# Transformer block: attention, pooled mixing, memory attention and gated feed-forward network

A Trainium2 kernel in Tile, and a series of changes to it. Each change is traced through the code, then its result is given.

The kernel splits operands into a high and a low F32R part, and `mm3` adds three matmuls per product into PSUM. In the memory-attention stage, 16 row tiles of 128 tokens are loaded into h1 tiles, `out_fox` adds two halves of the projected attention, `query` computes the row's scale and transposes it, and `mem_out` adds the memory result and stores the row to `h2d`. `in_order(EN.SP)` keeps the PE and SP streams in code order; the other engines are ordered by tracked reads and writes of each tile. Tiles of one tag share that tag's slots, and a new tile waits for the release of the tile that it replaces. `viewed` requests an F32R tile over the slot of an earlier F32 tile, so that `turned` can transpose its bytes on the PE, with `needs` naming the last writer.

## The inputs

The reference program's inputs, by name, type and shape:

~~~text
x: float32 [1, 2048, 1024]
mem: float32 [1, 256, 1024]
g_mix: float32 [1, 1024]
w_in: float32 [1, 1024, 2056]
b_forget: float32 [1, 8]
g_q_fox: float32 [1, 64]
g_k_fox: float32 [1, 64]
w_pool: float32 [1, 4, 128, 128]
pool_scale: float32 [1, 512]
w_out: float32 [1, 1024, 1024]
g_mem_q: float32 [1, 1024]
g_mem_kv: float32 [1, 1024]
w_mem_q: float32 [1, 1024, 512]
w_mem_kv: float32 [1, 1024, 1024]
g_q_mem: float32 [1, 128]
g_k_mem: float32 [1, 128]
w_mem_out: float32 [1, 512, 1024]
g_ffn: float32 [1, 1024]
w_gate_up: float32 [1, 1024, 5632]
w_down: float32 [1, 2816, 1024]
~~~

## The kernel

This version passes the check below. Parts that the changes do not touch are left out, as marked.

~~~python
from contextlib import ExitStack
import concourse.bass as bass
import concourse.tile as tile
from concourse import mybir
from concourse.masks import make_identity
from concourse._compat import with_exitstack
F32 = mybir.dt.float32
F32R = mybir.dt.float32r
AF = mybir.ActivationFunctionType
ALU = mybir.AluOpType
AX = mybir.AxisListType
PSUM = bass.MemoryType.PSUM
DRAM = bass.MemoryType.DRAM
P = 128
S = 2048
D = 1024
KD = D // P
NT = S // P
H = 8
DH = 64
FOXW = H * DH
POOLW = D - FOXW
NG = 4
MEM = 256
MH = 4
MW = MH * P
FF = 2816
NF = FF // P
EPS = 1e-6
BIG = 3.0e38
QKVF = 3 * FOXW + H
ZC = (0, 384, 768, 1152, QKVF)
WP = 1600
@with_exitstack
def block_kernel(ctx: ExitStack, tc: tile.TileContext, x, xT, memT, cols, rows, w_qkvf, w_p, w_pool, w_out,
                 w_mem_q, w_mem_kv, w_mem_out, w_gu, w_down, g_ffn_row, out):
    nc = tc.nc
    EN = mybir.EngineType
    in_order = lambda *more: tc.manual_schedule(engines={EN.PE, *more})
    act, dve, pool, pe, sp = nc.scalar, nc.vector, nc.gpsimd, nc.tensor, nc.sync
    def opened(stack, name, bufs=1, **kw):
        return stack.enter_context(tc.tile_pool(name=name, bufs=bufs, reuse_waits="tile", **kw))
    def f(ap):
        return ap.bitcast(F32)
    def turned(out, src):
        return pe.transpose(out.bitcast(F32R), src, identr[:])
    def needs(inst, *others):
        for o in others:
            tc.add_manual_dep(inst.ins, o.ins.name, mybir.DependencyInfo(mybir.DependencyClass.Sync, mybir.DependencyReason.DATA))
    def sub_hi(lo, src, hi, eng=None):
        (eng or dve).tensor_tensor(out=lo, in0=src, in1=f(hi), op=ALU.subtract)
    def mm3(ps, st, mv, first, last, goes_on=False):
        (sh, sl), (mh, ml) = st, mv
        pe.matmul(ps, lhsT=sh, rhs=mh, start=first, stop=False, skip_group_check=goes_on)
        pe.matmul(ps, lhsT=sh, rhs=ml, start=False, stop=False, skip_group_check=goes_on)
        pe.matmul(ps, lhsT=sl, rhs=mh, start=False, stop=last, skip_group_check=goes_on)
    def rsqrt(outp, ms, inv_n=None):
        if inv_n is not None:
            pool.tensor_scalar(out=ms, in0=ms, scalar1=inv_n, scalar2=EPS, op0=ALU.mult, op1=ALU.add)
        else:
            pool.tensor_scalar(out=ms, in0=ms, scalar1=EPS, scalar2=None, op0=ALU.add)
        n = ms.shape[-1]
        pool.tensor_tensor(out=outp, in0=ms, in1=mhalf[:, :n], op=ALU.pow)
    cst = opened(ctx, "cst")
    dr = opened(ctx, "dr", space=DRAM)
    colt = cst.tile([P, 32], F32, name="colt")
    sp.dma_start(colt[:], cols)
    rowt = cst.tile([P, 200], F32, name="rowt")
# ... lines 69 to 72 left out
    ident = cst.tile([P, P], F32, name="ident")
    make_identity(nc, ident[:])
    ones = cst.tile([P, P], F32, name="ones")
    pool.memset(ones[:], 1.0)
    gffn = cst.tile([P, KD], F32, name="gffn")
    mhalf = cst.tile([P, 16], F32, name="mhalf")
    pool.memset(mhalf[:], -0.5)
    gqs = rowt[:, :128].rearrange("p (a d) -> p a d", a=2)
    identr = cst.tile([P, P], F32R, name="identr")
    gqm = cst.tile([P, 1], F32, name="gqm")
    def more_constants():
        dve.tensor_copy(identr[:], ident[:])
        dve.tensor_scalar(out=gqf, in0=gqf, scalar1=-(DH ** -0.5), scalar2=None, op0=ALU.mult)
        dve.tensor_scalar(out=gqm[:], in0=gq_mem, scalar1=P ** -0.5, scalar2=None, op0=ALU.mult)
    rstd = cst.tile([P, NT], F32, name="rstd")
    qkT = [dr.tile([4, P, S], F32, name=f"qkT{n}") for n in range(2 * H // 4)]
    vd = dr.tile([H, P, NT, P], F32, name="vd")
    cd = dr.tile([P, P], F32, name="cd")
    ld = [dr.tile([P, 4], F32, name=f"ld{n}") for n in range(4 * H)]
    mkvd = dr.tile([4, P, 1024], F32, name="mkvd")
    catT = [dr.tile([FOXW, 512], F32, name=f"catT{n}") for n in range(4)]
    h1d = [dr.tile([P, D], F32, name=f"h1d{n}") for n in range(NT)]
    h2d = [dr.tile([P, D], F32, name=f"h2d{n}") for n in range(NT)]
    wod = [dr.tile([P, D], F32, name=f"wod{n}") for n in range(NG)]
    wqd = [dr.tile([2 * P, MW], F32, name=f"wqd{n}") for n in range(KD // 2)]
    xTk = xT.rearrange("(k p) t -> p k t", p=P)
    B = 256
    hps = ExitStack()
    hpa = opened(hps, "hpa")
    def slab(n, pl=None, dt=F32):
        n = ("qs", "kh", "kl", "cb")[n]
        return (pl or hpa).tile([P, S], dt, tag=n, name=n, bufs=1)
    xstack, lstack = ExitStack(), ExitStack()
    zp = opened(lstack, "zp")
    fl = zp.tile([P, H, NT], F32, name="fl")
    xp = opened(xstack, "xp", side="right")
    class Slots:
        def __init__(self, pl, shape, name, n):
            self.pl, self.shape, self.name = pl, shape, name
            self.free = list(range(n))
        def take(self, dt):
            n = self.free.pop(0)
            return n, self.pl.tile(self.shape, dt, tag=f"{self.name}{n}", name=f"{self.name}{n}", bufs=1)
    xsl = Slots(xp, [P, 2, B], "xl", 9)
    xlow = []
    def x_load(b, src=xTk, qs=range(4)):
        while len(xlow) > 4:
            xsl.free.append(xlow.pop(0))
# ... lines 121 to 126 left out
    def x_split(tiles, part=None, qs=range(4), join=True):
        for q in qs:
            n, raw = tiles[q]
            hi = xp.tile([P, 2, B], F32R, tag="xhi", name="xhi", bufs=8)
            act.copy(hi[:], raw[:])
            if part is not None:
                sq = xp.tile([P, 2, B], F32, tag="xsq", name="xsq", bufs=2)[:] if q else part
# ... lines 134 to 143 left out
    def x_part(tiles, k):
        return tuple(t_[:, k % 2] for t_ in tiles[k // 2])
    def x_parts(tiles):
        return tuple(zip(*(x_part(tiles, k) for k in range(KD))))
    def split_gain(hi, lo, raw, gain):
        act.activation(hi, raw, AF.Copy, scale=gain)
        dve.scalar_tensor_tensor(out=lo, in0=raw, scalar=gain, in1=f(hi), op0=ALU.mult, op1=ALU.subtract)
    def split(hi, lo, raw, gain=None, eng=None):
        if gain is None:
            act.copy(hi, raw)
            sub_hi(lo, raw, hi, eng)
        else:
            split_gain(hi, lo, raw, gain)
# ... lines 157 to 160 left out
    HIS = 16
    with ExitStack() as c0:
# ... lines 163 to 165 left out
        def token_sums(part, halves=1):
            ssp = tpp.tile([P, 2], F32, tag="ss", name="ss", bufs=1)
            for j in range(2):
                for c in range(halves):
                    pe.matmul(ssp[:, j:j + 1], lhsT=part[:, c, j * P:(j + 1) * P], rhs=ones[:, 0:1], start=c == 0,
                              stop=c == halves - 1)
            return ssp
        def token_rstd(ssp, outp):
            ms = xp.tile([P, 2], F32, tag="ms", name="ms", bufs=2)
            dve.tensor_copy(ms[:], ssp[:])
            rsqrt(outp, ms[:])
# ... lines 177 to 180 left out
        kv = [[kvp.tile([P, MW], F32, name=f"kv{m}{a}") for a in range(2)] for m in range(2)]
# ... lines 182 to 184 left out
        def w_in_hi(k, dt):
            return wa.tile([P, WP], dt, tag=f"wh{k}", name=f"wh{k}", bufs=1)
        def load_kv(k):
            wk[k] = w_in_hi(k, F32)[:, :2 * MW]
            sp.dma_start(wk[k], w_mem_kv[k * P:(k + 1) * P, :])
        def split_kv(k):
            t_ = slab(k % 3, dt=F32R)
            hi, lo = t_[:, :2 * MW], t_[:, 2 * MW:]
            w_ = MW if k == 0 else 2 * MW
            for c in range(0, 2 * MW, w_):
                split(hi[:, c:c + w_], lo[:, c:c + w_], wk[k][:, c:c + w_], g_mem_kv[:, k:k + 1])
            return hi, lo
        def load_w_in(k):
            n, raw = wsl.take(F32) if k < KD - 1 else (None, slab(3))
            w_raw[k] = n, raw[:, :QKVF]
            sp.dma_start(w_raw[k][1], w_qkvf[k * P:(k + 1) * P, :])
        def split_w_in(k):
            n, raw = w_raw[k]
            whi[k] = w_in_hi(k, F32R)[:, :QKVF]
            wlo[k] = wsl.take(F32R)[1][:, :QKVF]
            split(whi[k], wlo[k], raw, g_mix[:, k:k + 1])
            wsl.free.append(n)
        warm = slab(3, dt=F32R)
        pool.memset(f(warm[:, :512]), 0.0)
        wps = tpp.tile([P, B], F32, tag="ss", name="warm", bufs=1)
# ... lines 210 to 216 left out
        mpart = xp.tile([P, 2, B], F32, tag="part", name="part", bufs=1)
        mr = cst.tile([P, 2], F32, name="mr")
        for k in range(KD):
# ... lines 220 to 247 left out
            if k == 5:
                part = xp.tile([P, 2, B], F32, tag="part", name="part", bufs=1)
# ... lines 250 to 256 left out
        mks, msk = ([zp.tile([P, MH, P], F32, tag="st", name="mks", bufs=4) for _ in range(2)] for _ in range(2))
# ... lines 258 to 263 left out
        def mem_key_norms():
            for m in range(2):
                act.activation(msk[m][:], mks[m][:], AF.Square)
                ms = zp.tile([P, MH], F32, tag="mkms", name="mkms", bufs=2)
                dve.tensor_reduce(out=ms[:], in_=msk[m][:], axis=AX.X, op=ALU.add)
                rk = zp.tile([P, MH], F32, tag="mkr", name="mkr", bufs=2)
# ... lines 270 to 272 left out
        def mem_keys():
            for m in range(2):
                tp = tpp.tile([P, MH, P], F32, tag="tp", name="tp", bufs=3)
# ... lines 276 to 281 left out
        with ExitStack() as c1:
            zpp = opened(xstack, "zpp", space=PSUM)
            def project(i, j, hs, ls, ns, k_outer=False):
                zps = {n: zpp.tile([P, ZC[n + 1] - ZC[n]], F32, tag="z", name="zps", bufs=4) for n in ns}
# ... lines 286 to 290 left out
            def scaled(i, zps):
                z = slab(i % 2)
                for n in zps:
                    act.activation(z[:, ZC[n]:ZC[n + 1]], zps[n][:], AF.Copy, scale=rstd[:, i:i + 1])
                return z
# ... lines 296 to 301 left out
            def normed_heads(i, z):
# ... lines 303 to 312 left out
                ms = zp.tile([P, 2 * H], F32, tag="zms", name="zms", bufs=2)
                dve.tensor_reduce(out=ms[:], in_=qf, axis=AX.X, op=ALU.add)
                rq = zp.tile([P, 2 * H], F32, tag="zrq", name="zrq", bufs=2)
# ... lines 316 to 324 left out
            def head_parts(z, qn, rq):
                qf = qn.rearrange("p (h d) -> p h d", d=DH)
                zr = slab(2, dt=F32R)[:].rearrange("p (h a d) -> p h a d", h=2 * H, a=2)
                act.copy(zr[:, :, 0, :], qf)
                sub_hi(zr[:, :, 1, :], qf, zr[:, :, 0, :])
                return zr
            def split_heads(*st):
                gained_heads(*st)
                return head_parts(*st)
            def to_heads(i, zr, qs):
                for q in qs:
                    st = zp.tile([P, 4, P], F32, tag="st", name="st", bufs=4)
                    tp = tpp.tile([P, 4, P], F32, tag="tp", name="tp", bufs=3)
# ... lines 338 to 342 left out
            wp = opened(lstack, "wp")
            def project_p(hs, ls, zs, ks, gs=range(NG)):
                per = NG // len(zs)
                for k, g in ([(k, g) for k in ks for g in gs] if per == 1 else
                             [(k, g) for g in gs for k in ks]):
                    mm3(zs[g // per][:, g % per], (wph[k][:, g * P:(g + 1) * P], wpl[k][:, g * P:(g + 1) * P]),
                        (hs[k], ls[k]), k == 0, k == KD - 1)
            def put_w_p(pl, k):
                wph[k] = pl.tile([P, POOLW], F32R, name=f"wph{k}")
                wpl[k] = pl.tile([P, POOLW], F32R, name=f"wpl{k}")
            def load_w_p(k):
                if k < NPRE:
                    raw = zp.tile([P, 4, P], F32, tag="st", name="wpr", bufs=4)
                else:
                    raw = xp.tile([P, 2, B], F32, tag="xsq" if k == NPRE else "part", name="wpr",
                                  bufs=2 if k == NPRE else 1)
                w_raw[k] = raw[:].rearrange("p a c -> p (a c)")
                sp.dma_start(w_raw[k], w_p[k * P:(k + 1) * P, :])
            def split_w_p(k):
                split(wph[k][:], wpl[k][:], w_raw[k], g_mix[:, k:k + 1])
            def stat_diag(b):
                diag = xp.tile([P, 2, B], F32, tag="xsq", name="diag", bufs=2)[:, 0].rearrange("p (j t) -> p j t", j=2)
                for j in range(2):
                    dve.tensor_scalar(out=diag[:, j], in0=ident[:], scalar1=rstd[:, 2 * b + j:2 * b + j + 1],
                                      scalar2=None, op0=ALU.mult)
                return diag
            def stat_bcast(diag):
                rbp = tpp.tile([P, B], F32, tag="ss", name="rb", bufs=1)
                pe.matmul(rbp[:], lhsT=ones[:], rhs=diag, start=True, stop=True)
                return rbp
            def stat_rows(rbp):
                rb = xp.tile([P, 2, B], F32, tag="xsq", name="rbs", bufs=2)[:, 0]
                act.copy(rb, rbp[:])
                return rb
            def columns(b, zs, rb, prev):
                pT = pt.tile([P, NG, HIS + B], F32, tag="pT", name="pT", bufs=2)
# ... lines 379 to 387 left out
            def cumulated():
                HN = H * NT
                cp = lambda n: pt.tile([P, HN], F32, name=n)
# ... lines 391 to 400 left out
                tots = pt.tile([P, H, NT], F32, name="tots")
                car = pt.tile([P, H, NT], F32, name="car")
                tot = tpp.tile([P, HN], F32, tag="ss", name="tot", bufs=1)
# ... lines 404 to 409 left out
                loc = tpp.tile([P, HN], F32, tag="ss", name="loc", bufs=1)
# ... lines 411 to 413 left out
                ctp = tpp.tile([P, P], F32, tag="ss", name="ctp", bufs=1)
# ... lines 415 to 418 left out
            NPRE = 6
            NB = S // B
            zr, st_ = None, None
            for b in range(NB):
                hs, ls = x_parts(xt)
                for j in range(2):
# ... lines 425 to 457 left out
                    if j == 0:
                        if b + 1 < NB:
                            part = xp.tile([P, 2, B], F32, tag="part", name="part", bufs=1)
# ... lines 461 to 466 left out
            zs = [zpp.tile([P, 2, B], F32, tag="z", name="zp", bufs=4) for _ in range(NG)]
# ... lines 468 to 480 left out
            raw_pool = zp.tile([P, NG, P], F32, tag="st", name="wr", bufs=4)
# ... lines 482 to 484 left out
            for g in range(NG):
                wop_raw.append(pt.tile([P, D], F32, tag="xr", name="wr", bufs=4))
# ... lines 487 to 493 left out
    def load_values(h):
        v = hp.tile([P, NT, P], F32R, tag="v", name="v", bufs=2)
        sp.dma_start(f(v[:]), vd[h])
        return v
# ... lines 498 to 506 left out
    with xstack:
        def split_part(pl, raw, name):
            hi = pl.tile([P, 512], F32R, name=name + "h")
            lo = pl.tile([P, 512], F32R, name=name + "l")
            split(hi[:], lo[:], raw)
            return hi, lo
        wpT = [wp2.tile([P, NG, P], F32R, name=f"wpT{c}") for c in "hl"]
        def turn_w_pool():
            tp = tpp.tile([P, NG, P], F32, tag="tp", name="tp", bufs=3)
            for g in range(NG):
                pe.transpose(tp[:, g], raw_pool[:, g], ident[:])
            for g in range(NG):
                split_gain(wpT[0][:, g], wpT[1][:, g], tp[:, g], pscale[:, g:g + 1])
        def fold_w_pool():
            for a in range(2):
                for g in range(NG):
                    ps = zpp.tile([P, 512], F32, tag="z", name="fold", bufs=4)
                    hi, lo = wop[g, a]
                    mm3(ps[:], (wpT[0][:, g], wpT[1][:, g]), (hi[:], lo[:]), True, True)
                    split(hi[:], lo[:], ps[:])
        def windows(b, pT):
            cur = pT
            mixed = pt.tile([P, NG, B], F32, tag="mixed", name="mixed")
            for st in range(NG):
                sh = 1 << st
                lead = 2 * sh - 1
                nx = pt.tile([P, NG, HIS + B], F32, tag=f"s{st % 2}", name=f"s{st}")
# ... lines 534 to 544 left out
        def mixed_parts(mixed):
            mxh = pt.tile([P, NG, B], F32R, tag="mxh", name="mxh", bufs=2)
            mxl = pt.tile([P, NG, B], F32R, tag="mxl", name="mxl", bufs=2)
            act.copy(mxh[:], mixed[:])
            sub_hi(mxl[:], mixed[:], mxh[:])
            return mxh, mxl
        def out_pool(b, mxh, mxl):
            for j in range(2):
                i = 2 * b + j
                ts = slice(j * P, (j + 1) * P)
                if b < NB - 1:
                    xr = pt.tile([P, D], F32, tag="xr", name="xr", bufs=4)[:]
# ... lines 557 to 559 left out
                for a in range(2):
                    ps = tpp.tile([P, 512], F32, tag="tp", name="oo", bufs=3)
# ... lines 562 to 567 left out
        with in_order():
            mixed, mxs, wop = {}, {}, {}
            for n in range(NB + 2):
                if 0 < n < NB:
                    hs, ls = nxt
                    zs = [zpp.tile([P, 2, B], F32, tag="z", name="zp", bufs=4) for _ in range(2)]
# ... lines 574 to 592 left out
                if n == NB:
                    lstack.close()
                    hp = opened(hps, "hp")
                    x_last = hp.tile([P, 2, D], F32, tag="v", name="xr", bufs=2)
# ... lines 597 to 610 left out
                if n == 1:
                    for a in range(2):
                        for g in range(NG):
                            wop[g, a] = split_part(wq_, wop_raw[g][:, a * 512:(a + 1) * 512], f"wop{g}{a}")
    LEAD, LAG = 22, 3
    EX, X2, INV = 7, 2, 2
    BACK, SCALE, ADDED = 22, 12, 8
    SHARE, RECIP = 8, 4
    rest, last_parts = [], []
    hpb = opened(hps, "hpb")
    wof, wq, cats = {}, {}, {}
    def load_cat(i):
        c = (wdp.tile([P, NT, P], F32R, tag="wd", name="v", bufs=1) if i == 1 else
             hp.tile([P, NT, P], F32R, tag="v", name="v", bufs=2))
        cats[i] = c[:, :NG], c[:, NG:2 * NG], f(c[:, 2 * NG:3 * NG]), f(c[:, 2 * NG:]), c[:, 2 * NG:]
        sp.dma_start(cats[i][2], catT[i // 4][:, i % 4 * P:(i % 4 + 1) * P].rearrange("(k p) t -> p k t", p=P))
    def split_cat(i):
        hi, lo, raw = cats[i][:3]
        dve.tensor_copy(hi, raw)
        sub_hi(lo, raw, hi)
    with ExitStack() as c0:
        spool = opened(c0, "spool")
# ... lines 633 to 637 left out
        def later(n, fn):
            due.append([n, fn])
        def tick():
            for e_ in due:
                e_[0] -= 1
            for e_ in [e_ for e_ in due if e_[0] <= 0]:
                due.remove(e_)
                e_[1]()
        def row_tile(b, g, dt):
            n, w_ = f"s{b}g{g}", min(1024, 512 * (b + 1) - 1024 * g)
            t_ = spool.tile([P, 4 * w_ + 2], dt, tag=n, name=n, bufs=1)
            if dt == F32R:
                dve.memset(f(t_[:, 4 * w_:]), 0.0)
            return t_[:, :4 * w_].rearrange("p (q c) -> p q c", q=4)
        def score_items(unit):
            h, b = unit["u"]
            qs, kh, kl, cb, v = unit["head"]
            unit["l"] = l = tpool.tile([P, 4, 2], F32, tag="l", name="l", bufs=4)
# ... lines 656 to 658 left out
            for q in range(4):
# ... lines 660 to 662 left out
                cm = hp.tile([P, 512], F32, tag="cm", name="cm", bufs=3)
# ... lines 664 to 666 left out
                mx = tpool.tile([P, 5], F32, tag="mx", name="mx", bufs=8)
                for c in range(b + 1):
# ... lines 669 to 671 left out
                    ps = sps.tile([P, 512], F32, tag="s", name="sps", bufs=3)
# ... lines 673 to 682 left out
                        def expo(s=s, l=l, q=q, ng=ng, n=n, g=0):
                            v_ = s[g][:, :min(1024, n - 1024 * g)]
                            unit["exps"][g].append(act.activation(v_, v_, AF.Exp, bias=ng, scale=-1.0,
                                                                  accum_out=l[:, q, g:g + 1]))
# ... lines 687 to 691 left out
        def inverse(unit):
            h, b = unit["u"]
            l = unit["l"]
            li = tpool.tile([P, 4], F32, tag="li", name="li", bufs=8)
            pool.tensor_tensor(out=li[:], in0=l[:, :, 0], in1=l[:, :, 1], op=ALU.add)
            def turned_over():
                dve.reciprocal(li[:], li[:])
                sp.dma_start(ld[4 * h + b], li[:])
                later(BACK - RECIP, lambda: inverse_back(unit))
            later(RECIP, turned_over)
        def inverse_back(unit):
            h, b = unit["u"]
            unit["lb"] = lbs = tpool.tile([P, 512], F32, tag="lbs", name="lbs", bufs=3)
            sp.dma_start(lbs[:], ld[4 * h + b].rearrange("t q -> (t q)").partition_broadcast(P))
        def finish(unit, acc):
            h, b = unit["u"]
            fo = tpool.tile([P, 512], F32, tag="fo", name="fo", bufs=3)
# ... lines 709 to 713 left out
            later(SCALE, lambda: scale(unit, fo))
        def scale(unit, fo):
            h, b = unit["u"]
            rows = P if h < H - 1 else DH
# ... lines 718 to 724 left out
        def value_items(unit):
# ... lines 726 to 728 left out
            acc = aps.tile([P, 512], F32, tag="acc", name="acc", bufs=2)
            wait = []
            state = dict(n=0)
            def weighted(j, qa, ph, pl):
                for pm in (ph, pl):
                    state["n"] += 1
                    pe.matmul(acc[:, qa * P:], lhsT=v[:, j, :], rhs=pm[:, qa * P:], start=state["n"] == 1,
                              stop=state["n"] == 2 * nk)
            def step(flush=False):
                for e_ in list(wait):
                    e_[0] -= 1
                    if e_[0] < 0 or flush:
                        wait.remove(e_)
                        weighted(*e_[1])
            for j in range(nk):
# ... lines 744 to 749 left out
                tp = tps.tile([P, 512], F32, tag="tp", name="tp", bufs=3)
# ... lines 751 to 754 left out
                ph = tpool.tile([P, 512], F32R, tag="ph", name="ph", bufs=5)
                pl = tpool.tile([P, 512], F32R, tag="pl", name="pl", bufs=5)
# ... lines 757 to 762 left out
                if nchunk[0] % SHARE == 0 and 0 < j < nk - 4 and not (h == H - 1 and b >= 2):
                    lag += 2
                    pf = tpool.tile([P, 512], F32, tag="pf", name="pf", bufs=2)
# ... lines 766 to 774 left out
            def drain():
                step(True)
                finish(unit, acc)
# ... lines 778 to 780 left out
        def halves(pl):
            t_ = [slab(n, pl, F32R) for n in range(4)]
            return [(t_[n // 4][:, n % 4 * 512:(n % 4 + 1) * 512], t_[2 + n // 4][:, n % 4 * 512:(n % 4 + 1) * 512])
                        for n in range(8)]
        def load_w_of():
            for n, (hi, lo) in enumerate(halves(hpa)):
                g, a = n // 2, n % 2
                wof[g, a] = hi, lo
                sp.dma_start(f(lo), wod[g][:, a * 512:(a + 1) * 512])
                later(10 + 4 * n, lambda hi=hi, lo=lo: split(hi, lo, f(lo), eng=pool))
# ... lines 791 to 813 left out
        def all_values():
            for un in units:
                yield from value_items(un)
        with in_order(EN.DVE, EN.Activation):
            sg, vg = all_scores(), all_values()
            lead, more = 0, True
            while True:
# ... lines 821 to 824 left out
                else:
                    n = next(vg, None)
                    if n is None:
                        break
                    lead -= 1
# ... lines 830 to 834 left out
    def viewed(pl, tag, w, eng):
        v_ = pl.tile([P, w + 16], F32R, tag=tag, name=tag, bufs=1)
        eng.memset(f(v_[:, w:]), 0.0)
        return v_[:, :w]
    def turn(bank, src, n, hi, lo, gain=None, after=None):
        for q in range(0, n, 4):
            tp = bank()
            for e_ in range(4):
                if after is None:
                    pe.transpose(tp[:, e_], src[:, q + e_], ident[:])
                else:
                    needs(turned(tp[:, e_], src[:, q + e_]), after)
            if gain is None:
                act.copy(hi(q), tp[:])
                sub_hi(lo(q), tp[:], hi(q))
            else:
                act.activation(hi(q), tp[:], AF.Copy, scale=gain)
                dve.scalar_tensor_tensor(out=lo(q), in0=tp[:], scalar=gain, in1=f(hi(q)), op0=ALU.mult,
                                         op1=ALU.subtract)
    FT = 512
    hTd = [dr.tile([KD, P, FT], F32, name=f"hTd{n}") for n in range(S // FT)]
    actd = [[dr.tile([P, FT], F32, name=f"act{t}b{n}") for n in range(S // FT)] for t in range(NF)]
    SLABS = ("x11", "x12", "s2", "s1")
    NK = NF // 2
    wsum = [{f"t{n}": dr.tile([P, FT], F32, name=f"wt{n}k{k}") for n in range(1, 5)} for k in range(NK)]
    act_sum = [[{f"s{n}": dr.tile([P, FT], F32, name=f"as{n}k{k}p{p_}") for n in range(1, 5)} for k in range(NK)]
               for p_ in range(2)]
    late_d = {op: [dr.tile([P, FT], F32, name=f"{op}d{j}") for j in range(4)] for op in ("s3", "s4")}
    ops = {}
    def slab_op(op):
        n = SLABS.index(op)
        hi, lo = (slab(2 * (n % 2) + c, (hpa, hpb)[n // 2], F32R) for c in range(2))
        ops[op] = [(hi[:, j * FT:(j + 1) * FT], lo[:, j * FT:(j + 1) * FT]) for j in range(4)]
# ... lines 868 to 872 left out
        def put(nm, v):
            if nm in names:
                split(*ops[nm][j], v)
            elif nm in late_d:
                pool.dma_start(late_d[nm][j][:], v)
# ... lines 878 to 890 left out
    LATE = 4
    def turn_normed(i, q, hn, tp, st, after=None):
        for e_ in range(4):
            src = hn[:, e_ * P:(e_ + 1) * P]
            if after is None:
                pe.transpose(tp[:, e_], src, ident[:])
            else:
                needs(turned(tp[:, e_], src), after)
        dve.tensor_tensor(out=st[:], in0=tp[:], in1=gffn[:, q:q + 4].unsqueeze(2).to_broadcast([P, 4, P]), op=ALU.mult)
        pool.dma_start(hTd[i // 4][q:q + 4, :, i % 4 * P:(i % 4 + 1) * P].rearrange("k p t -> p k t"), st[:])
    def raw_in_v(j):
        v = hp.tile([P, 4, FT], F32, tag="v", name="xraw", bufs=2)
        return [v[:, n] for n in range(4)]
    places = []
    def word_pair():
        if not places:
            places.extend(range(8))
        t_ = pair_place(places.pop(0))
        return t_[:, 0], t_[:, 1]
    def weights_raw(t, pl, tag):
        raw = pl.tile([P, KD, 2, P], F32, tag=tag, name="graw", bufs=2 if tag == "v" else 1)
        sp.dma_start(raw[:], w_gu[t].rearrange("p (k a c) -> p k a c", k=KD, a=2))
        return raw
    def weight_ops(raw):
        b = {(kh, a): raw[:, 4 * kh:4 * kh + 4, a] for kh in range(2) for a in range(2)}
        quad = lambda v: v.rearrange("p (k c) -> p k c", k=4)
        sum_ = lambda n: quad(hp.tile([P, FT], F32, tag="cm", name=n, bufs=3)[:])
        w = {}
        def put(nm, v):
            w[nm] = hi, lo = word_pair()
            split(quad(hi), quad(lo), v)
# ... lines 922 to 939 left out
    def pair_place(n):
        return (last_pair[0] if n == 7 else wwp).tile([P, 2, 512], F32R, tag=f"ww{n}", name=f"ww{n}", bufs=1)
    with ExitStack() as c0:
        ptp = opened(c0, "ptp")
        h1p = opened(c0, "h1p")
        w4 = opened(c0, "w4")
        tk = opened(c0, "tk")
        bigp = opened(c0, "bigp", space=PSUM)
        def h1t(i):
            h1 = h1p.tile([P, D], F32, tag="h1", name="h1", bufs=6)
            sp.dma_start(h1[:], h1d[i][:])
            return h1
        h1s = {}
        def load_tile(i):
            h1s[i] = h1t(i)
            for c in (i, i + 1):
                if c < NT and c not in cats:
                    load_cat(c)
                    split_cat(c)
        def out_fox(i, a):
            h1, (hi, lo) = h1s[i], cats[i][:2]
            ps = bigp.tile([P, 512], F32, tag="mm", name="mmps", bufs=2)
            for g in range(NG):
                mm3(ps[:], (hi[:, g], lo[:, g]), wof[g, a], g == 0, g == NG - 1)
            as_ = slice(a * 512, (a + 1) * 512)
            dve.tensor_tensor(out=h1[:, as_], in0=ps[:], in1=h1[:, as_], op=ALU.add)
            if a == 1 and i > 1:
                sp.dma_start(cats[i][3], h1[:].rearrange("p (k d) -> p k d", k=KD))
        def transposed(src, n, hi, lo, gain=None, tag="tp", after=None):
            turn(lambda: bigp.tile([P, 4, P], F32, tag=tag, name="tp2", bufs=2), src, n, hi, lo, gain, after)
        def query(h1, first=False, row=None):
            hT = wdp.tile([P, 2, KD, P], F32R, tag="wd", name="hT", bufs=1)
            hTh, hTl = hT[:, 0], hT[:, 1]
            def turn_row():
                for q in range(0, KD, 4):
                    tp = bigp.tile([P, 4, P], F32, tag="tp", name="tp2", bufs=2)
                    for e_ in range(q, q + 4):
                        if row is None:
                            pe.transpose(tp[:, e_ - q], h1[:, e_ * P:(e_ + 1) * P], ident[:])
                        else:
                            turned(tp[:, e_ - q], row[:, e_])
                    act.copy(hTh[:, q:q + 4], tp[:])
                    sub_hi(hTl[:, q:q + 4], tp[:], hTh[:, q:q + 4])
            if first:
                turn_row()
                junk = ptp.tile([P, D + 16], F32, tag="pm1", name="junk", bufs=1)[:, :D]
            else:
                junk = hTl.rearrange("p k t -> p (k t)")
            ms = tk.tile([P, 1], F32, tag="hms", name="hms", bufs=2)
            act.activation(junk, h1[:], AF.Square, scale=1.0 / 32.0, accum_out=ms[:])
            r = tk.tile([P, 1], F32, tag="hr", name="hr", bufs=3)
            rsqrt(r[:], ms[:])
            if not first:
                turn_row()
            return r, hTh, hTl
        def query_norm(r, hTh, hTl):
            ps = bigp.tile([P, 512], F32, tag="mm", name="mmps", bufs=2)
            for k in range(KD):
                mm3(ps[:], (hTh[:, k], hTl[:, k]), wq[k], k == 0, k == KD - 1)
            mqt = ptp.tile([P, MW + 16], F32, tag="mq", name="mq", bufs=1)
            mq = mqt[:, :MW].rearrange("p (h d) -> p h d", h=MH)
            act.activation(mqt[:, :MW], ps[:], AF.Copy, scale=r[:])
            sq = hp.tile([P, MH, P], F32, tag="cm", name="mqsq", bufs=3)
            act.activation(sq[:], mq, AF.Square)
            ms4 = tk.tile([P, MH], F32, tag="ms4", name="ms4", bufs=2)
            dve.tensor_reduce(out=ms4[:], in_=sq[:], axis=AX.X, op=ALU.add)
            r4 = tk.tile([P, MH], F32, tag="r4", name="r4", bufs=2)
            rsqrt(r4[:], ms4[:], 1.0 / P)
            done = pool.tensor_tensor(out=mq, in0=mq, in1=r4[:].unsqueeze(2).to_broadcast([P, MH, P]), op=ALU.mult)
            return viewed(ptp, "mq", MW, pool).rearrange("p (h d) -> p h d", h=MH), done
        def query_t(mq, done):
            mqt = pair_place(4)[:].rearrange("p a (h t) -> p a h t", h=MH)
            mqh, mql = mqt[:, 0], mqt[:, 1]
            transposed(mq, MH, lambda q: mqh, lambda q: mql, gqm[:], after=done)
            return mqh, mql
        def softmax(i, mqh, mql, late):
            sc = bigp.tile([P, MH, MEM], F32, tag="sc", name="scps", bufs=1)
            for h in range(MH):
                mm3(sc[:, h], (mqh[:, h], mql[:, h]), (mkh[:, h], mkl[:, h]), True, True)
            ng = tk.tile([P, MH], F32, tag="ng4", name="ng4", bufs=2)
            dve.tensor_reduce(out=ng[:], in_=sc[:], axis=AX.X, op=ALU.max, negate=True)
            pmt = ptp.tile([P, D + 16], F32, tag=f"pm{i % 2}", name="pm", bufs=1)
            pm = pmt[:, :D].rearrange("p (h m) -> p h m", h=MH)
            l4 = tk.tile([P, MH], F32, tag="l4", name="l4", bufs=2)
            for h in range(MH):
                act.activation(pm[:, h], sc[:, h], AF.Exp, bias=ng[:, h:h + 1], scale=1.0, accum_out=l4[:, h:h + 1])
            dve.reciprocal(l4[:], l4[:])
            eng = dve if late else pool
            done = eng.tensor_tensor(out=pm, in0=pm, in1=l4[:].unsqueeze(2).to_broadcast([P, MH, MEM]), op=ALU.mult)
            return viewed(ptp, f"pm{i % 2}", D, eng), done
        def weights_tm(pm, done, pTh, pTl, j):
            ts = slice(j * P, (j + 1) * P)
            transposed(pm.rearrange("p (n t) -> p n t", n=2 * MH), 2 * MH,
                       lambda q: pTh[:].rearrange("p h m t -> p (h m) t")[:, q:q + 4, ts],
                       lambda q: pTl[:].rearrange("p h m t -> p (h m) t")[:, q:q + 4, ts], tag="mo" if j else "tp",
                       after=done)
        def mem_values(pTh, pTl):
            moh, mol = (pair_place(n)[:].rearrange("p a (h t) -> p (a h) t", t=B) for n in (5, 6))
            for h2 in range(2):
                mo = bigp.tile([P, 2, B], F32, tag="mo", name="mops", bufs=2)
                for e_ in range(2):
                    h = 2 * h2 + e_
                    hs_ = slice(h * P, (h + 1) * P)
                    for m in range(2):
                        mm3(mo[:, e_], (mvh[:, m, hs_], mvl[:, m, hs_]), (pTh[:, h, m], pTl[:, h, m]), m == 0, m == 1)
                act.copy(moh[:, 2 * h2:2 * h2 + 2], mo[:])
                sub_hi(mol[:, 2 * h2:2 * h2 + 2], mo[:], moh[:, 2 * h2:2 * h2 + 2])
            return moh, mol
        def mem_out(i, h1, mo, a):
            ts = slice((i % 2) * P, (i % 2 + 1) * P)
            as_ = slice(a * 512, (a + 1) * 512)
            ps = bigp.tile([P, 512], F32, tag="mm", name="mmps", bufs=2)
            for k in range(MH):
                mm3(ps[:], (mo[0][:, k, ts], mo[1][:, k, ts]), (wm[k, a][0][:], wm[k, a][1][:]),
                    k == 0, k == MH - 1)
            dve.tensor_tensor(out=h1[:, as_], in0=ps[:], in1=h1[:, as_], op=ALU.add)
            if a == 1:
                pool.dma_start(h2d[i][:], h1[:])
                if i >= NT - LATE:
                    return
                last = i == NT - 5
                hn = (h1p.tile([P, D], F32, tag="h1", name="hn", bufs=6) if last else
                      ptp.tile([P, D + 16], F32, tag=f"pm{i % 2}", name="hn", bufs=1))[:, :D]
                ms = tk.tile([P, 1], F32, tag="fms", name="fms", bufs=2)
                act.activation(hn, h1[:], AF.Square, scale=1.0 / 32.0, accum_out=ms[:])
                r = tk.tile([P, 1], F32, tag="fr", name="fr", bufs=2)
                rsqrt(r[:], ms[:])
                done = act.activation(hn, h1[:], AF.Copy, scale=r[:])
                hns[i] = (hn, None) if last else (viewed(ptp, f"pm{i % 2}", D, pool), done)
        hns = {}
        def ffn_turn(i):
            hn, after = hns.pop(i)
            own = h1p.tile([P, KD, P], F32, tag="h1", name="hst", bufs=6) if i == NT - 5 else None
            for q in range(0, KD, 4):
                turn_normed(i, q, hn[:, q * P:(q + 4) * P], bigp.tile([P, 4, P], F32, tag="tp", name="tp2", bufs=2),
                            own[:, q:q + 4] if own is not None else hp.tile([P, 4, P], F32, tag="cm", name="hst", bufs=3),
                            after)
        def token_steps():
            for j in range(4):
                yield from token_ops(0, j, raw_in_v(j), SLABS)
        todo = token_steps()
        tokens = lambda n: [next(todo, None) for _ in range(n)]
        with in_order(EN.SP):
            qd, mqd, qtd, pmd, pts, mod = {}, {}, {}, {}, {}, {}
            load_cat(1)
            split_cat(1)
# ... lines 1086 to 1089 left out
            qd[0] = query(h1s[0], True)
            for job in last_parts:
                job()
            mkv = [pair_place(n)[:].rearrange("p a c -> p (a c)") for n in range(4)]
            mkh, mkl = (t_.rearrange("p (h m) -> p h m", h=MH) for t_ in mkv[:2])
            mvh, mvl = (t_.rearrange("p (m c) -> p m c", m=2) for t_ in mkv[2:])
            wm = {}
            for n in range(NT + 1):
                if n < NT:
                    mqd[n] = query_norm(*qd.pop(n))
                if n - 5 in hns and n < NT:
                    ffn_turn(n - 5)
                ahead = n < 4
                i = n + 2 if ahead else n + 1
                if i < NT and i not in h1s:
                    load_tile(i)
                    if not ahead:
                        for a in range(2):
                            out_fox(i, a)
                if n < 2:
                    for e_ in range(2 * n, 2 * n + 2):
                        sp.dma_start(f(mkv[e_]), mkvd[e_])
                elif n < 4:
                    for h in range(2 * n - 4, 2 * n - 2):
                        for a in range(2):
                            wm[h, a] = hi, lo = [w4.tile([P, 512], F32R, name=f"wm{h}{a}{c}") for c in "hl"]
                            raw = hp.tile([P, 512], F32, tag="cm", name="wmr", bufs=3)
# ... lines 1117 to 1132 left out
                if 0 <= i < NT:
                    if i % 2 == 0:
                        pts[i // 2] = [ptp.tile([P, MH, 2, B], F32R, tag=t, name=t, bufs=1) for t in ("pTh", "pTl")]
# ... lines 1136 to 1141 left out
                elif i < NT:
                    mem_out(i, h1s[i], mod[i // 2], 0)
                if n + 1 < NT:
                    qd[n + 1] = query(h1s[n + 1], False, cats[n + 1][4] if n else None)
                if ahead:
                    out_fox(n + 2, 1)
                elif i < NT:
                    mem_out(i, h1s.pop(i), mod[i // 2], 1)
                if n < NT:
                    qtd[n] = query_t(*mqd.pop(n))
                if n >= NT - 1:
                    tokens(1)
            out_mem = lambda i, a: mem_out(i, h1s[i], mod[i // 2], a)
            out_mem(NT - 3, 0)
            tokens(1)
# ... lines 1157 to 1166 left out
    with hps, ExitStack() as c0:
# ... lines 1168 to 1170 left out
        temp = lambda n: fb.tile([P, FT], F32, tag="t", name=n, bufs=14)[:]
        bank = lambda n: fps.tile([P, FT], F32, tag=f"bk{n}", name=f"bk{n}", bufs=1)[:]
        OPS = ("x11", "x12", "s2", "s1", "s3", "s4", "x22")
        def late_ops():
            for op in ("s4", "s3", "x22"):
                ops[op] = [tuple(fb.tile([P, FT], F32R, tag=f"{op}{c}{j}", name=f"{op}{c}{j}", bufs=1)[:]
                                 for c in "hl") for j in range(4)]
        def load_late(op):
            late_raw[op] = [temp("xr") for _ in range(4)]
            for j in range(4):
                sp.dma_start(late_raw[op][j], hTd[1][j + 4] if op == "x22" else late_d[op][j][:])
        def put_late(op):
            for j in range(4):
                split(*ops[op][j], late_raw[op][j])
        late_raw = {}
        def late_tile(i):
            halves = [temp("h2") for _ in range(2)]
            ms = fb.tile([P, 2], F32, tag="fms", name="fms", bufs=2)
# ... lines 1189 to 1192 left out
            r = fb.tile([P, 1], F32, tag="fr", name="fr", bufs=2)
# ... lines 1194 to 1196 left out
            def turn_(a):
                turn_normed(i, 4 * a, halves[a], bank(6 + a).rearrange("p (k t) -> p k t", k=4),
                            fb.tile([P, 4, P], F32, tag="hst", name="hst", bufs=1))
# ... lines 1200 to 1212 left out
        def load_down(k):
            down_raw[k] = raw = wdp.tile([P, 4, FT], F32, tag="wd", name="wdr", bufs=1)
            for c in range(2):
                sp.dma_start(raw[:, 2 * c:2 * c + 2],
                             w_down[:, (2 * k + c) * P:(2 * k + c + 1) * P, :].rearrange("a p c -> p a c"))
        def act_sums(ps_, k, blocks, names):
            to = lambda nm: act_sum[ps_][k][nm]
            for nm in names:
# ... lines 1221 to 1224 left out
                pool.dma_start(to(nm)[:], blocks[nm])
        def product(ps, wop, xop, first):
            for j in range(4):
                cs = slice(j * P, (j + 1) * P)
                mm3(ps, (wop[0][:, cs], wop[1][:, cs]), ops_now[xop][j], first and j == 0, j == 3, not first)
        def gate_up(ps_, between, follow, head, turned=0):
            prev = None
            blocks = {}
# ... lines 1233 to 1285 left out
        def down(ps_, between):
            X, Y = ((0, 1, 2, 6), (3, 4, 5, 7))[::1 if ps_ == 0 else -1]
# ... lines 1288 to 1297 left out
            for n, (xs, wsrc, banks, begins, to) in enumerate(products):
# ... lines 1299 to 1304 left out
                def part(j, k, x, w):
                    mm3(ps[j], (x[0][:, j * P:(j + 1) * P], x[1][:, j * P:(j + 1) * P]), w,
                        begins and k == 0, k == NK - 1, not begins)
                def residual(j):
                    o = temp("o")
                    rows_, cs = place(j)
                    sp.dma_start(o, h2d[rows_.start // P][:, cs])
                    return o
                def take(j, fresh):
                    o = outs[to][j]
                    dve.tensor_tensor(out=o, in0=ps[j], in1=o, op=ALU.add)
                    if not fresh or to == "21":
                        rows_, cs = place(j)
                        pool.dma_start(out[rows_, cs], o)
                fresh = to not in outs
                kept = {}
                for k in range(NK):
                    for job in between.get(step, ()):
                        job()
                    if step % 2 == 0:
                        raw = hp.tile([P, 4, FT], F32, tag="v", name="draw", bufs=2)
# ... lines 1326 to 1346 left out
        TAIL = 3
        with in_order(EN.SP):
# ... lines 1349 to 1360 left out
            def next_ops(j):
# ... lines 1362 to 1365 left out
                raw = wdp.tile([P, 4, FT], F32, tag="wd", name="xraw", bufs=1)
# ... lines 1367 to 1400 left out
def kernel(**inputs):
# ... lines 1402 to 1405 left out
    for name, a in _laid_out(inputs).items():
        arrays[f"in_{name}_dram"] = a
        args.append(nc.dram_tensor(f"in_{name}_dram", a.shape, mybir.dt.from_np(a.dtype), kind="ExternalInput").ap())
    args.append(nc.dram_tensor("out_0_dram", (S, D), F32, kind="ExternalOutput").ap())
# ... lines 1410 to 1414 left out
~~~

## The check

Each version is built for the chip and then run in the instruction-level simulator with its race detector on. The run must end, and the outputs must be finite and agree with the reference within bounds. A version can fail by a data race (a PSUM bank conflict among them), a semaphore race, a deadlock, NaN or inf, wrong values, a read of memory that it has not written, or a refusal by the build. The simulator fills memory that was never written with NaN and refuses most reads of bytes that still belong to an earlier tile. Tile gives a tile its slot at its first write; tiles of one tag take their slots in the order in which the code first writes them, while other ready work may be reordered; a deadlock over slots is found when the kernel is built.

## Change 1, to the kernel above

~~~diff
--- before.py
+++ after.py
@@ -622,10 +622,10 @@
     def load_cat(i):
         c = (wdp.tile([P, NT, P], F32R, tag="wd", name="v", bufs=1) if i == 1 else
              hp.tile([P, NT, P], F32R, tag="v", name="v", bufs=2))
-        cats[i] = c[:, :NG], c[:, NG:2 * NG], f(c[:, 2 * NG:3 * NG]), f(c[:, 2 * NG:]), c[:, 2 * NG:]
+        cats[i] = c[:, :NG], c[:, NG:2 * NG], f(c[:, 2 * NG:3 * NG])
         sp.dma_start(cats[i][2], catT[i // 4][:, i % 4 * P:(i % 4 + 1) * P].rearrange("(k p) t -> p k t", p=P))
     def split_cat(i):
-        hi, lo, raw = cats[i][:3]
+        hi, lo, raw = cats[i]
         dve.tensor_copy(hi, raw)
         sub_hi(lo, raw, hi)
     with ExitStack() as c0:
@@ -957,31 +957,21 @@
                     load_cat(c)
                     split_cat(c)
         def out_fox(i, a):
-            h1, (hi, lo) = h1s[i], cats[i][:2]
+            h1, (hi, lo, _) = h1s[i], cats[i]
             ps = bigp.tile([P, 512], F32, tag="mm", name="mmps", bufs=2)
             for g in range(NG):
                 mm3(ps[:], (hi[:, g], lo[:, g]), wof[g, a], g == 0, g == NG - 1)
             as_ = slice(a * 512, (a + 1) * 512)
             dve.tensor_tensor(out=h1[:, as_], in0=ps[:], in1=h1[:, as_], op=ALU.add)
-            if a == 1 and i > 1:
-                sp.dma_start(cats[i][3], h1[:].rearrange("p (k d) -> p k d", k=KD))
         def transposed(src, n, hi, lo, gain=None, tag="tp", after=None):
             turn(lambda: bigp.tile([P, 4, P], F32, tag=tag, name="tp2", bufs=2), src, n, hi, lo, gain, after)
-        def query(h1, first=False, row=None):
+        def query(h1, first=False):
             hT = wdp.tile([P, 2, KD, P], F32R, tag="wd", name="hT", bufs=1)
             hTh, hTl = hT[:, 0], hT[:, 1]
-            def turn_row():
-                for q in range(0, KD, 4):
-                    tp = bigp.tile([P, 4, P], F32, tag="tp", name="tp2", bufs=2)
-                    for e_ in range(q, q + 4):
-                        if row is None:
-                            pe.transpose(tp[:, e_ - q], h1[:, e_ * P:(e_ + 1) * P], ident[:])
-                        else:
-                            turned(tp[:, e_ - q], row[:, e_])
-                    act.copy(hTh[:, q:q + 4], tp[:])
-                    sub_hi(hTl[:, q:q + 4], tp[:], hTh[:, q:q + 4])
+            turn_h = lambda: transposed(h1[:].rearrange("p (k d) -> p k d", k=KD), KD, lambda q: hTh[:, q:q + 4],
+                                        lambda q: hTl[:, q:q + 4])
             if first:
-                turn_row()
+                turn_h()
                 junk = ptp.tile([P, D + 16], F32, tag="pm1", name="junk", bufs=1)[:, :D]
             else:
                 junk = hTl.rearrange("p k t -> p (k t)")
@@ -990,7 +980,7 @@
             r = tk.tile([P, 1], F32, tag="hr", name="hr", bufs=3)
             rsqrt(r[:], ms[:])
             if not first:
-                turn_row()
+                turn_h()
             return r, hTh, hTl
         def query_norm(r, hTh, hTl):
             ps = bigp.tile([P, 512], F32, tag="mm", name="mmps", bufs=2)
@@ -1142,7 +1132,7 @@
                 elif i < NT:
                     mem_out(i, h1s[i], mod[i // 2], 0)
                 if n + 1 < NT:
-                    qd[n + 1] = query(h1s[n + 1], False, cats[n + 1][4] if n else None)
+                    qd[n + 1] = query(h1s[n + 1])
                 if ahead:
                     out_fox(n + 2, 1)
                 elif i < NT:
~~~

The change drops the DMA that copies each finished h1 row from row 2 on into its cats tile, and query now transposes h1 itself through transposed and ident for every row. Two things are to be checked: whether every remaining use of cats fits a tuple of three entries, and whether query's transposes read h1 after both out_fox adds and before mem_out overwrites it.

`load_cat` now stores three views of a [P, 16, P] tile, blocks 0-3, 4-7 and 8-11, and loads into `cats[i][2]`. `split_cat` unpacks three names, `out_fox` unpacks `(hi, lo, _)`, and `load_tile` asks only `c not in cats`. The index 3 leaves with the row DMA, and the index 4 with the `row` argument. No printed use reaches past index 2.

For rows 2 to 5 the last add is `out_fox(n + 2, 1)` late in iterations 0 to 3, and their query stands in the next iteration. From row 6 on, both `out_fox(i, a)` calls stand in the iteration of `query(h1s[n + 1])`, ahead of it. The Square and the eight `pe.transpose` calls read the h1 tile that those adds write, so the tracked read-after-write makes them wait.

`mem_out` adds into the same tile. Its `ps` comes from `mem_values`, whose weights come from this row's own query, so the add is traced later, and write-after-read tracking holds it behind the Square and all eight transposes.

Verdict: it passes the check.

Result: the version passed the check.

## Change 2, on top of change 1

~~~diff
--- before.py
+++ after.py
@@ -843,7 +843,7 @@
                 if after is None:
                     pe.transpose(tp[:, e_], src[:, q + e_], ident[:])
                 else:
-                    needs(turned(tp[:, e_], src[:, q + e_]), after)
+                    needs(turned(tp[:, e_], src[:, q + e_]), *(after if isinstance(after, tuple) else (after,)))
             if gain is None:
                 act.copy(hi(q), tp[:])
                 sub_hi(lo(q), tp[:], hi(q))
@@ -945,10 +945,24 @@
         w4 = opened(c0, "w4")
         tk = opened(c0, "tk")
         bigp = opened(c0, "bigp", space=PSUM)
+        turns_ = [0]
+        def h1_tile(name):
+            turns_[0] += 1
+            tag = f"h1{(turns_[0] - 1) % 6}"
+            return tag, h1p.tile([P, D + 16], F32, tag=tag, name=name, bufs=1)[:, :D]
+        h1tag = {}
         def h1t(i):
-            h1 = h1p.tile([P, D], F32, tag="h1", name="h1", bufs=6)
-            sp.dma_start(h1[:], h1d[i][:])
+            h1tag[i], h1 = h1_tile("h1")
+            sp.dma_start(h1, h1d[i][:])
             return h1
+        def turned_row(i):
+            v_ = viewed(h1p, h1tag[i], D, pool)
+            h1s[i] = None
+            return v_
+        def own_again(i):
+            t_ = h1p.tile([P, D + 16], F32, tag=h1tag[i], name="h1", bufs=1)
+            pool.memset(t_[:, D:], 0.0)
+            h1s[i] = t_[:, :D]
         h1s = {}
         def load_tile(i):
             h1s[i] = h1t(i)
@@ -962,25 +976,28 @@
             for g in range(NG):
                 mm3(ps[:], (hi[:, g], lo[:, g]), wof[g, a], g == 0, g == NG - 1)
             as_ = slice(a * 512, (a + 1) * 512)
-            dve.tensor_tensor(out=h1[:, as_], in0=ps[:], in1=h1[:, as_], op=ALU.add)
+            added[i, a] = dve.tensor_tensor(out=h1[:, as_], in0=ps[:], in1=h1[:, as_], op=ALU.add)
+        added = {}
         def transposed(src, n, hi, lo, gain=None, tag="tp", after=None):
             turn(lambda: bigp.tile([P, 4, P], F32, tag=tag, name="tp2", bufs=2), src, n, hi, lo, gain, after)
-        def query(h1, first=False):
+        def query(i, first=False):
             hT = wdp.tile([P, 2, KD, P], F32R, tag="wd", name="hT", bufs=1)
             hTh, hTl = hT[:, 0], hT[:, 1]
-            turn_h = lambda: transposed(h1[:].rearrange("p (k d) -> p k d", k=KD), KD, lambda q: hTh[:, q:q + 4],
-                                        lambda q: hTl[:, q:q + 4])
+            ms = tk.tile([P, 1], F32, tag="hms", name="hms", bufs=2)
+            sq = act.activation(hTl.rearrange("p k t -> p (k t)"), h1s[i], AF.Square, scale=1.0 / 32.0, accum_out=ms[:])
+            h1 = turned_row(i)
+            turn_h = lambda: transposed(h1.rearrange("p (k d) -> p k d", k=KD), KD, lambda q: hTh[:, q:q + 4],
+                                        lambda q: hTl[:, q:q + 4], after=(added[i, 0], added[i, 1]))
             if first:
                 turn_h()
                 junk = ptp.tile([P, D + 16], F32, tag="pm1", name="junk", bufs=1)[:, :D]
             else:
                 junk = hTl.rearrange("p k t -> p (k t)")
-            ms = tk.tile([P, 1], F32, tag="hms", name="hms", bufs=2)
-            act.activation(junk, h1[:], AF.Square, scale=1.0 / 32.0, accum_out=ms[:])
             r = tk.tile([P, 1], F32, tag="hr", name="hr", bufs=3)
             rsqrt(r[:], ms[:])
             if not first:
                 turn_h()
+            own_again(i)
             return r, hTh, hTl
         def query_norm(r, hTh, hTl):
             ps = bigp.tile([P, 512], F32, tag="mm", name="mmps", bufs=2)
@@ -1042,24 +1059,24 @@
             for k in range(MH):
                 mm3(ps[:], (mo[0][:, k, ts], mo[1][:, k, ts]), (wm[k, a][0][:], wm[k, a][1][:]),
                     k == 0, k == MH - 1)
-            dve.tensor_tensor(out=h1[:, as_], in0=ps[:], in1=h1[:, as_], op=ALU.add)
+            needs(dve.tensor_tensor(out=h1[:, as_], in0=ps[:], in1=h1[:, as_], op=ALU.add), added[i, 0], added[i, 1])
             if a == 1:
-                pool.dma_start(h2d[i][:], h1[:])
+                pool.dma_start(h2d[i][:], h1)
                 if i >= NT - LATE:
                     return
                 last = i == NT - 5
-                hn = (h1p.tile([P, D], F32, tag="h1", name="hn", bufs=6) if last else
-                      ptp.tile([P, D + 16], F32, tag=f"pm{i % 2}", name="hn", bufs=1))[:, :D]
+                hn = (h1_tile("hn")[1] if last else
+                      ptp.tile([P, D + 16], F32, tag=f"pm{i % 2}", name="hn", bufs=1)[:, :D])
                 ms = tk.tile([P, 1], F32, tag="fms", name="fms", bufs=2)
-                act.activation(hn, h1[:], AF.Square, scale=1.0 / 32.0, accum_out=ms[:])
+                act.activation(hn, h1, AF.Square, scale=1.0 / 32.0, accum_out=ms[:])
                 r = tk.tile([P, 1], F32, tag="fr", name="fr", bufs=2)
                 rsqrt(r[:], ms[:])
-                done = act.activation(hn, h1[:], AF.Copy, scale=r[:])
+                done = act.activation(hn, h1, AF.Copy, scale=r[:])
                 hns[i] = (hn, None) if last else (viewed(ptp, f"pm{i % 2}", D, pool), done)
         hns = {}
         def ffn_turn(i):
             hn, after = hns.pop(i)
-            own = h1p.tile([P, KD, P], F32, tag="h1", name="hst", bufs=6) if i == NT - 5 else None
+            own = h1_tile("hst")[1].rearrange("p (k t) -> p k t", k=KD) if i == NT - 5 else None
             for q in range(0, KD, 4):
                 turn_normed(i, q, hn[:, q * P:(q + 4) * P], bigp.tile([P, 4, P], F32, tag="tp", name="tp2", bufs=2),
                             own[:, q:q + 4] if own is not None else hp.tile([P, 4, P], F32, tag="cm", name="hst", bufs=3),
@@ -1077,7 +1094,7 @@
                 load_tile(n)
                 for a in range(2):
                     out_fox(n, a)
-            qd[0] = query(h1s[0], True)
+            qd[0] = query(0)
             for job in last_parts:
                 job()
             mkv = [pair_place(n)[:].rearrange("p a c -> p (a c)") for n in range(4)]
@@ -1132,7 +1149,7 @@
                 elif i < NT:
                     mem_out(i, h1s[i], mod[i // 2], 0)
                 if n + 1 < NT:
-                    qd[n + 1] = query(h1s[n + 1])
+                    qd[n + 1] = query(n + 1)
                 if ahead:
                     out_fox(n + 2, 1)
                 elif i < NT:
~~~

The change gives h1 rows six single-slot tags, transposes each row through an F32R tile from viewed, then returns it to F32 with own_again, which memsets the last 16 columns. Two things are to be checked: whether mem_out's add finds the row intact in the own_again tile, and whether the Square and the transposes read h1 complete after both out_fox adds.

Row 0's tile from `h1_tile` receives columns 0 to 1023 from `sp.dma_start(h1, h1d[i][:])` and the two `out_fox` adds. `own_again` requests another [P, 1040] tile of that one-slot tag, and its only write there is `pool.memset(t_[:, D:], 0.0)`, 16 columns. `h1s[0]` becomes `t_[:, :D]`. The next printed reader is `mem_out`'s add for row 0, a DVE read of `in1=h1[:, as_]`, columns 0 to 511. No printed line wrote those columns through this tile; they still belong to row 0's `h1_tile` tile. `needs` orders the add behind `added` but makes no writer for it, so the check refuses the read.

The Square reads the tile that the adds wrote, and tracking orders it. The transposes are `turned` calls on a `viewed` tile, the PE read that the passing kernel makes of `mq`, `pm` and `hn`, and `after` names both adds.

On a chip the row would survive: one slot serves all three tiles, and both memsets touch only bytes 4096 to 4159. The rule that this read breaks is the simulator's.

Verdict: it reads memory that it has not written, or goes out of bounds.

Result: the version read memory that it had not written, or went out of bounds.

~~~text
RuntimeError: Attempt to read data for sbuf tensor h1_11976 (id: 1807) accessed memory that's potentially conflicting with
  - h1_11890 (line 952, id: 1800)
~~~

## Change 3, on top of change 1

~~~diff
--- before.py
+++ after.py
@@ -843,7 +843,7 @@
                 if after is None:
                     pe.transpose(tp[:, e_], src[:, q + e_], ident[:])
                 else:
-                    needs(turned(tp[:, e_], src[:, q + e_]), after)
+                    needs(turned(tp[:, e_], src[:, q + e_]), *(after if isinstance(after, tuple) else (after,)))
             if gain is None:
                 act.copy(hi(q), tp[:])
                 sub_hi(lo(q), tp[:], hi(q))
@@ -945,10 +945,22 @@
         w4 = opened(c0, "w4")
         tk = opened(c0, "tk")
         bigp = opened(c0, "bigp", space=PSUM)
+        turns_ = [0]
+        def h1_tile(name):
+            turns_[0] += 1
+            tag = f"h1{(turns_[0] - 1) % 6}"
+            return tag, h1p.tile([P, D + 16], F32, tag=tag, name=name, bufs=1)[:, :D]
+        h1tag = {}
         def h1t(i):
-            h1 = h1p.tile([P, D], F32, tag="h1", name="h1", bufs=6)
-            sp.dma_start(h1[:], h1d[i][:])
+            h1tag[i], h1 = h1_tile("h1")
+            sp.dma_start(h1, h1d[i][:])
             return h1
+        def turned_row(i):
+            v_ = viewed(h1p, h1tag[i], D, pool)
+            h1s[i] = None
+            return v_
+        def own_again(i):
+            h1s[i] = h1p.tile([P, D + 16], F32, tag=h1tag[i], name="h1", bufs=1)[:, :D]
         h1s = {}
         def load_tile(i):
             h1s[i] = h1t(i)
@@ -962,25 +974,29 @@
             for g in range(NG):
                 mm3(ps[:], (hi[:, g], lo[:, g]), wof[g, a], g == 0, g == NG - 1)
             as_ = slice(a * 512, (a + 1) * 512)
-            dve.tensor_tensor(out=h1[:, as_], in0=ps[:], in1=h1[:, as_], op=ALU.add)
+            added[i, a] = dve.tensor_tensor(out=h1[:, as_], in0=ps[:], in1=h1[:, as_], op=ALU.add)
+        added = {}
         def transposed(src, n, hi, lo, gain=None, tag="tp", after=None):
             turn(lambda: bigp.tile([P, 4, P], F32, tag=tag, name="tp2", bufs=2), src, n, hi, lo, gain, after)
-        def query(h1, first=False):
+        def query(i, first=False):
             hT = wdp.tile([P, 2, KD, P], F32R, tag="wd", name="hT", bufs=1)
             hTh, hTl = hT[:, 0], hT[:, 1]
-            turn_h = lambda: transposed(h1[:].rearrange("p (k d) -> p k d", k=KD), KD, lambda q: hTh[:, q:q + 4],
-                                        lambda q: hTl[:, q:q + 4])
+            ms = tk.tile([P, 1], F32, tag="hms", name="hms", bufs=2)
+            h1 = turned_row(i)
+            turn_h = lambda: transposed(h1.rearrange("p (k d) -> p k d", k=KD), KD, lambda q: hTh[:, q:q + 4],
+                                        lambda q: hTl[:, q:q + 4], after=(added[i, 0], added[i, 1]))
             if first:
                 turn_h()
                 junk = ptp.tile([P, D + 16], F32, tag="pm1", name="junk", bufs=1)[:, :D]
             else:
                 junk = hTl.rearrange("p k t -> p (k t)")
-            ms = tk.tile([P, 1], F32, tag="hms", name="hms", bufs=2)
-            act.activation(junk, h1[:], AF.Square, scale=1.0 / 32.0, accum_out=ms[:])
             r = tk.tile([P, 1], F32, tag="hr", name="hr", bufs=3)
+            sq = act.activation(junk, f(h1), AF.Square, scale=1.0 / 32.0, accum_out=ms[:])
+            needs(sq, added[i, 0], added[i, 1])
             rsqrt(r[:], ms[:])
             if not first:
                 turn_h()
+            own_again(i)
             return r, hTh, hTl
         def query_norm(r, hTh, hTl):
             ps = bigp.tile([P, 512], F32, tag="mm", name="mmps", bufs=2)
@@ -1044,22 +1060,22 @@
                     k == 0, k == MH - 1)
             dve.tensor_tensor(out=h1[:, as_], in0=ps[:], in1=h1[:, as_], op=ALU.add)
             if a == 1:
-                pool.dma_start(h2d[i][:], h1[:])
+                pool.dma_start(h2d[i][:], h1)
                 if i >= NT - LATE:
                     return
                 last = i == NT - 5
-                hn = (h1p.tile([P, D], F32, tag="h1", name="hn", bufs=6) if last else
-                      ptp.tile([P, D + 16], F32, tag=f"pm{i % 2}", name="hn", bufs=1))[:, :D]
+                hn = (h1_tile("hn")[1] if last else
+                      ptp.tile([P, D + 16], F32, tag=f"pm{i % 2}", name="hn", bufs=1)[:, :D])
                 ms = tk.tile([P, 1], F32, tag="fms", name="fms", bufs=2)
-                act.activation(hn, h1[:], AF.Square, scale=1.0 / 32.0, accum_out=ms[:])
+                act.activation(hn, h1, AF.Square, scale=1.0 / 32.0, accum_out=ms[:])
                 r = tk.tile([P, 1], F32, tag="fr", name="fr", bufs=2)
                 rsqrt(r[:], ms[:])
-                done = act.activation(hn, h1[:], AF.Copy, scale=r[:])
+                done = act.activation(hn, h1, AF.Copy, scale=r[:])
                 hns[i] = (hn, None) if last else (viewed(ptp, f"pm{i % 2}", D, pool), done)
         hns = {}
         def ffn_turn(i):
             hn, after = hns.pop(i)
-            own = h1p.tile([P, KD, P], F32, tag="h1", name="hst", bufs=6) if i == NT - 5 else None
+            own = h1_tile("hst")[1].rearrange("p (k t) -> p k t", k=KD) if i == NT - 5 else None
             for q in range(0, KD, 4):
                 turn_normed(i, q, hn[:, q * P:(q + 4) * P], bigp.tile([P, 4, P], F32, tag="tp", name="tp2", bufs=2),
                             own[:, q:q + 4] if own is not None else hp.tile([P, 4, P], F32, tag="cm", name="hst", bufs=3),
@@ -1077,7 +1093,7 @@
                 load_tile(n)
                 for a in range(2):
                     out_fox(n, a)
-            qd[0] = query(h1s[0], True)
+            qd[0] = query(0)
             for job in last_parts:
                 job()
             mkv = [pair_place(n)[:].rearrange("p a c -> p (a c)") for n in range(4)]
@@ -1132,7 +1148,7 @@
                 elif i < NT:
                     mem_out(i, h1s[i], mod[i // 2], 0)
                 if n + 1 < NT:
-                    qd[n + 1] = query(h1s[n + 1])
+                    qd[n + 1] = query(n + 1)
                 if ahead:
                     out_fox(n + 2, 1)
                 elif i < NT:
~~~

The change rotates h1 rows over six single-slot tags, squares and transposes each row through an F32R tile from viewed, and has own_again request an F32 tile of the same tag. Two things are to be checked: whether the own_again tile holds its slot before mem_out's add reads h1 from it, and whether the Square on f(h1) follows both out_fox adds.

`own_again` only requests a tile, and a slot is given at the first write. For row 0 that first write is `mem_out`'s own add, which reads `in1=h1[:, as_]` of the same tile. Those columns were written through row 0's `h1_tile` tile, so this read is a fault. It would be met second, because the add needs the attention computed from `query(0)`.

In `query(0)`, `first` is False, so the Square comes ahead of `turn_h()`. Its `needs(sq, added[i, 0], added[i, 1])` puts it behind both adds, so the order holds. Its source `f(h1)` is columns 0 to 1023 of the tile from `viewed`, and the one write to that tile is `eng.memset(f(v_[:, w:]), 0.0)`, columns 1024 to 1039. The row was loaded and summed through the `h1_tile` tile and still belongs to it. The passing kernel's printed reads of `viewed` tiles are PE reads in `turned`; this one is an ACT read.

The check refuses this Square on row 0. A chip would read the finished row there, since the tag has one slot and the memset lies past the row.

Verdict: it reads memory that it has not written, or goes out of bounds.

Result: the version read memory that it had not written, or went out of bounds.

~~~text
RuntimeError: Attempt to read data for sbuf tensor h10_11956 (id: 1805) accessed memory that's potentially conflicting with
  - h1_11890 (line 952, id: 1800)
~~~

## Change 4, to the kernel above

~~~diff
--- before.py
+++ after.py
@@ -1018,7 +1018,7 @@
                 mm3(sc[:, h], (mqh[:, h], mql[:, h]), (mkh[:, h], mkl[:, h]), True, True)
             ng = tk.tile([P, MH], F32, tag="ng4", name="ng4", bufs=2)
             dve.tensor_reduce(out=ng[:], in_=sc[:], axis=AX.X, op=ALU.max, negate=True)
-            pmt = ptp.tile([P, D + 16], F32, tag=f"pm{i % 2}", name="pm", bufs=1)
+            pmt = ptp.tile([P, D + 2], F32, tag=f"pm{i % 2}", name="pm", bufs=1)
             pm = pmt[:, :D].rearrange("p (h m) -> p h m", h=MH)
             l4 = tk.tile([P, MH], F32, tag="l4", name="l4", bufs=2)
             for h in range(MH):
@@ -1059,7 +1059,7 @@
                     return
                 last = i == NT - 5
                 hn = (h1p.tile([P, D], F32, tag="h1", name="hn", bufs=6) if last else
-                      ptp.tile([P, D + 16], F32, tag=f"pm{i % 2}", name="hn", bufs=1))[:, :D]
+                      ptp.tile([P, D + 2], F32, tag=f"pm{i % 2}", name="hn", bufs=1))[:, :D]
                 ms = tk.tile([P, 1], F32, tag="fms", name="fms", bufs=2)
                 act.activation(hn, h1[:], AF.Square, scale=1.0 / 32.0, accum_out=ms[:])
                 r = tk.tile([P, 1], F32, tag="fr", name="fr", bufs=2)
@@ -1087,7 +1087,7 @@
                 load_tile(n)
                 for a in range(2):
                     out_fox(n, a)
-            qd[0] = query(h1s[0], True)
+            qd[0] = query(h1s[0])
             for job in last_parts:
                 job()
             mkv = [pair_place(n)[:].rearrange("p a c -> p (a c)") for n in range(4)]
@@ -1142,7 +1142,7 @@
                 elif i < NT:
                     mem_out(i, h1s[i], mod[i // 2], 0)
                 if n + 1 < NT:
-                    qd[n + 1] = query(h1s[n + 1], False, cats[n + 1][4] if n else None)
+                    qd[n + 1] = query(h1s[n + 1])
                 if ahead:
                     out_fox(n + 2, 1)
                 elif i < NT:
~~~

The change narrows the pm and hn tiles to D + 2 columns, and makes every query call use the defaults for first and row. Two things are to be checked: whether viewed's D + 16 tile of the same tag takes over the bytes where pm or hn left its row, and whether query(h1s[0]) can use hTl as junk before its transposes fill it.

Tags `pm0` and `pm1` have one slot each, sized to their largest tile. `viewed` still asks for 1040 columns, 4160 bytes, so the slot keeps that size while `pm` and `hn` ask for 1026 columns, 4104 bytes. All start at the slot's start, and the row is `[:, :D]`, bytes 0 to 4095, in each. The memset in `viewed` writes bytes 4096 to 4159, beyond the row, after the earlier tile's release. `needs` puts every `turned` read behind `done`, the last write of `pm` or `hn`. The PE reads then find the row whole, through the same `viewed` calls that the passing kernel makes.

With `first` False, `query(h1s[0])` takes `hTl` as `junk`, 8 blocks of 128 columns. The Square writes it, and `turn_row` follows; its two passes, q = 0 and 4, rewrite all 8 blocks through `sub_hi`. Both write one `hT` tile, so write-after-write tracking orders them, and `query_norm` reads `hTl` only afterwards.

With `row` None, each call transposes h1 itself through `ident[:]`. The h1 tile holds both `out_fox` adds, which tracking orders ahead of the reads.

Verdict: it passes the check.

Result: the version passed the check.
